# A change to a kernel

A Trainium2 kernel in Tile. Each change is traced through the code before it is run; then its result is given, and at the end why.

## The inputs

From the reference program:

~~~python
D_MODEL = 1024
BATCH = 1
SEQ = 256
DEPTH = 2
CHUNK = 64
SB_BLOCK = 128
EPS = 1e-6
GLA_HEADS = 4
GLA_HEAD_K = 64
GLA_HEAD_V = 128
GLA_DK = GLA_HEADS * GLA_HEAD_K
GLA_DV = GLA_HEADS * GLA_HEAD_V
GLA_GATE_RANK = 16
GLA_GATE_NORMALIZER = 16.0
SB_HEADS = 8
SB_HEAD_DIM = 64
SB_D = SB_HEADS * SB_HEAD_DIM
MIX_WIDTH = GLA_DV + SB_D
IN_WIDTH = 2 * GLA_DK + 2 * GLA_DV + GLA_GATE_RANK + 3 * SB_D
CONV_WIDTH = 31
D_FF = -(-8 * D_MODEL // (3 * 256)) * 256
N_EVEN = (DEPTH + 1) // 2
N_ODD = DEPTH // 2
DEPTH_2 = 1
RET_HEADS = 4
RET_QK_DIM = 256
RET_V_DIM = 256
RET_QK = RET_HEADS * RET_QK_DIM
RET_V = RET_HEADS * RET_V_DIM
POOL_WINDOWS = (2, 4, 8, 16)
POOL_GROUPS = 4
POOL_GROUP_DIM = 256
POOL_WIDTH = POOL_GROUPS * POOL_GROUP_DIM
N_BRANCH = 2
IN_WIDTH_2 = 2 * RET_QK + 2 * RET_V + POOL_WIDTH + N_BRANCH * D_MODEL
D_FF_2 = 2816
ROPE_BASE = 10000.0
NORM_EPS = 1e-6
FFN_RES_WEIGHT = 0.5
_drawn_inputs = setup_inputs
def setup_inputs(seed=0):
    out = dict(first_inputs(seed))
    for name, value in second_inputs(seed + 1).items():
        if name != "x":
            out[name + "_2"] = value
    return out
def setup_inputs(seed=0):
    import zlib
    import numpy as np
    out = dict(_drawn_inputs(seed))
    spreads = {}
    factors = {'hy_sb_q_norm': 4.607,
     'hy_sb_k_norm': 5.044,
     'cv_b_pw1': 5.343,
     'cv_ln_b': 5.667,
     'cv_b_pw2': 3.514,
     'norm_ffn1_2': 8.0,
     'norm_mix_2': 5.706,
     'gate_bias_2': 8.0,
     'pool_scale_2': 25.351,
     'norm_ffn2_2': 29.088,
     'norm_final_2': 8.269}
    for name, (base, spread) in spreads.items():
        noise = np.random.default_rng([zlib.crc32(name.encode()), seed]).standard_normal(out[name].shape)
        drawn = base * np.exp(spread * noise) if base else spread * noise
        out[name] = __import__('jax').numpy.asarray(drawn.astype(out[name].dtype))
    for name, factor in factors.items():
        out[name] = (out[name] * factor).astype(out[name].dtype)
    return out
~~~

## The kernel

This version passes the check below. Parts that the changes do not touch are left out, as marked.

~~~python
from contextlib import ExitStack
import numpy as np
import concourse.bass as bass
import concourse.tile as tile
from concourse import mybir
from concourse._compat import with_exitstack
F32 = mybir.dt.float32
F32R = mybir.dt.float32r
I32 = mybir.dt.int32
AF = mybir.ActivationFunctionType
ALU = mybir.AluOpType
PSUM = bass.MemoryType.PSUM
P = 128
T = 256
D = 1024
KT = D // P
DFF = 2816
NF = DFF // P
CW = 31
PAD = CW - 1
EPS = 1e-6
CH = 2048
POOL_WINDOWS = (2, 4, 8, 16)
NK = 272
KG_AT = 4
NRAW = 3
NPART = 14
PW = 512
VEC = {}
# ... lines 30 to 38 left out
NV = _at
CST = {}
# ... lines 41 to 44 left out
NCST = _at
# ... lines 46 to 55 left out
    def put(name, v):
        a, n = CST[name]
        c[:, a:a + n] = v
    put("ident", np.eye(P))
    put("ntri", -(i[:, None] > i[None, :]).astype(f))
    same = (i[:, None] // 64) == (i[None, :] // 64)
# ... lines 62 to 64 left out
    def put2(name, v):
        a, n = CST2[name]
        c2[:, a:a + n] = np.asarray(v).reshape(P, n)
    half = 128
# ... lines 69 to 75 left out
    same = (s_ // 64) == (t_ // 64)
# ... lines 77 to 93 left out
def two_blocks(ctx: ExitStack, tc, xT, wall, wkg, vec, cst, cst2, gate2, out):
    nc = tc.nc
    const = ctx.enter_context(tc.tile_pool(name="const", bufs=1))
    wraw = ctx.enter_context(tc.tile_pool(name="wraw", bufs=NRAW))
    whl = ctx.enter_context(tc.tile_pool(name="whl", bufs=NPART))
    big = ctx.enter_context(tc.tile_pool(name="big", bufs=20))
    tmp = ctx.enter_context(tc.tile_pool(name="tmp", bufs=2))
    hid = ctx.enter_context(tc.tile_pool(name="hid", bufs=4))
    pacc = ctx.enter_context(tc.tile_pool(name="pacc", bufs=1, space=PSUM))
    pwk = ctx.enter_context(tc.tile_pool(name="pwk", bufs=4, space=PSUM))
    ctx.enter_context(tc.manual_schedule())
    uid = [0]
    def nm(s):
        uid[0] += 1
        return f"{s}_{uid[0]}"
    BUFS = {"h": 5, "xs": 8, "keep": 4, "c2": 4, "big": 20}
    def b512(s, dt=F32, tag="big"):
        return big.tile([P, 512], dt, tag=tag, name=nm(s), bufs=BUFS[tag])
    def t512(s, dt=F32):
        return tmp.tile([P, 512], dt, tag="t512", name=nm(s), bufs=6)
    def t384(s, n=384):
        return tmp.tile([P, 384], F32, tag="t384", name=nm(s), bufs=6)[:, :n]
    def small(s, n, dt=F32):
        return tmp.tile([P, n], dt, tag=f"sm_{s}{n}", name=nm(s))
    def ps512(s):
        return pwk.tile([P, 512], F32, tag="wk", name=nm(s))
    def acc512(i):
        return pacc.tile([P, 512], F32, tag=f"acc{i}", name=nm(f"acc{i}"))
    def v3(ap, a):
        return ap.rearrange("p (a t) -> p a t", a=a)
    def half(i):
        return slice(i * T, i * T + T)
    def mm(o, a, b, start, stop, skip=False):
        nc.tensor.matmul(o, a, b, start=start, stop=stop, skip_group_check=skip)
    def lowpart(lo, x, hi):
        nc.vector.tensor_tensor(lo, x, hi.bitcast(F32), ALU.subtract)
    sides = []
    def side(g):
        sides.append(g)
    def tick(feed=None):
        for g in list(sides):
            if next(g, sides) is sides:
                sides.remove(g)
        if feed is None:
            feed = 4 if len(ws.out) - ws.taken < 6 else 3 if ws.extra else 2
        ws.feed(feed)
    class Weights:
        def __init__(self):
            self.chunks = []
            n = 0
            for i in range(wall.shape[0]):
                if i == KG_AT:
                    for j in range(2):
                        self.chunks.append((wkg[:, j * 4 * NK:(j + 1) * 4 * NK], NK))
                self.chunks.append((wall[i], PW))
            self.parts = [(c, j) for c in range(len(self.chunks)) for j in range(4)]
            self.raw, self.out, self.freed, self.taken = [], [], set(), 0
            self.ring, self.more, self.extra, self.cap, self.apart = [], [], 0, None, ()
            self.low = nc.vector
        def dma(self):
            src, w = self.chunks[len(self.raw)]
            raw = wraw.tile([P, CH], F32, tag="raw", name=nm("raw"))
            nc.sync.dma_start(raw[:, :4 * w], src)
            self.raw.append(raw)
        def room(self):
            n = len(self.out)
            return n < len(self.parts) and (n in self.apart or self.own() or self.lent())
        def own(self):
            return len(self.ring) < NPART or self.ring[-NPART] in self.freed
        def lent(self):
            return sum(i not in self.freed for i in self.more[-self.extra:]) < self.extra if self.extra else False
        def make(self):
            assert self.room(), len(self.out)
# ... lines 167 to 169 left out
            if len(self.out) not in self.apart and self.own():
                self.ring.append(len(self.out))
                hi, lo = (whl.tile([P, PW], F32R, tag=t, name=nm(t))[:, :w] for t in ("hi", "lo"))
            else:
                if len(self.out) not in self.apart:
                    self.more.append(len(self.out))
                hi, lo = (b512(t, F32R)[:, :w] for t in ("hi", "lo"))
            nc.scalar.activation(hi, raw, AF.Copy)
            self.low.tensor_tensor(lo, raw, hi.bitcast(F32), ALU.subtract)
            self.out.append((hi, lo))
            if j == 3 and len(self.raw) < len(self.chunks):
                self.dma()
        def feed(self, n):
            while n > 0 and self.room() and not (self.cap and len(self.out) >= self.cap):
                self.make()
                n -= 1
        def take(self, n=1):
            ids = list(range(self.taken, self.taken + n))
            self.taken += n
            while len(self.out) < self.taken:
                self.make()
            return ids
        def free(self, ids):
            self.freed.update(ids)
    ws = Weights()
    class Cols:
        def __init__(self, width=256, n=4):
            self.ids, self.w, self.n = [], width, n
        def at(self, k, c, n):
            per = KT // self.n
            while len(self.ids) <= k // per:
                self.ids += ws.take()
            hi, lo = ws.out[self.ids[k // per]]
            o = (k % per) * self.w + c
            return hi[:, o:o + n], lo[:, o:o + n]
        def free(self):
            ws.free(self.ids)
    xh = [None] * KT
    xl = [None] * KT
    def fm(o, ch, c, ks=range(KT), skip=False, first=True):
        for k in ks:
            wh, wl = ch.at(k, c, P)
            mm(o, wh, xh[k], first and k == 0, False, skip)
            mm(o, wh, xl[k], False, False, skip)
            mm(o, wl, xh[k], False, k == KT - 1, skip)
    def tm(o, ch, tt, n, ks=range(KT), skip=False, first=True):
        ts = slice(tt * P, tt * P + P)
        for k in ks:
            wh, wl = ch.at(k, 0, n)
            mm(o, xh[k][:, ts], wh, first and k == 0, False, skip)
            mm(o, xl[k][:, ts], wh, False, False, skip)
            mm(o, xh[k][:, ts], wl, False, k == KT - 1, skip)
    class KGemm:
        def __init__(self, order, rhs, done, tail=4, halves=None):
            self.acc, self.halves = None, halves
            self.order, self.rhs, self.done, self.tail = order, rhs, done, tail
            self.ids = {}
        def take(self, i):
            if i not in self.ids:
                self.ids[i] = ws.take(2)
        def one(self, i, d):
            if self.acc is None:
                self.acc = [acc512(b) for b in range(4)]
            self.take(i)
            wh, wl = ws.out[self.ids[i][d // 4]]
            h, l = self.rhs(self.order[i])
            o = self.acc[d // 2][:, half(d % 2)]
            cs = slice((d % 4) * P, (d % 4) * P + P)
            last = i == len(self.order) - 1
            mm(o, wh[:, cs], h, i == 0 and d % 2 == 0, False, True)
            mm(o, wh[:, cs], l, False, False, True)
            mm(o, wl[:, cs], h, False, last, True)
        def step(self, i):
            if i < len(self.order) - self.tail:
                for d in range(8):
                    self.one(i, d)
                ws.free(self.ids[i])
                tick()
        def finish(self):
            n = len(self.order)
            a = n - self.tail
            for b in range(2):
                for i in range(a, n - 1):
                    for d in (2 * b, 2 * b + 1):
                        self.one(i, d)
                tick(8 - len(ws.out) + ws.taken)
            for b in range(4):
                todo = [(i, d) for i in range(n - 1 if b < 2 else a, n) for d in (2 * b, 2 * b + 1)]
                if self.halves and b == 3:
                    todo.sort(key=lambda x: x[1])
                for i, d in todo:
                    self.one(i, d)
                    if self.halves and b == 3 and i == n - 1:
                        self.halves(d, self.acc[b])
                if self.halves and b == 3:
                    return
                if b % 2:
                    ws.free([self.ids[i][b // 2] for i in range(a, n)])
                self.done(b, self.acc[b])
                tick(8 - len(ws.out) + ws.taken)
        def run(self, late=0):
            for i in range(late):
                for d in range(6):
                    self.one(i, d)
            for i in range(late):
                for d in (6, 7):
                    self.one(i, d)
                ws.free(self.ids[i])
            if late:
                tick()
            for i in range(late, len(self.order) - self.tail):
                self.step(i)
            self.finish()
    vecs = const.tile([P, NV], F32, name="vecs")
    csts = const.tile([P, NCST], F32, name="csts")
    g2 = const.tile([17, 256], F32, name="g2")
    h = [b512(f"h{b}", tag="h") for b in range(4)]
    nc.sync.dma_start(h[0], xT[:, 0:512])
    nc.scalar.dma_start(vecs[:, :8], vec[:, :8])
    raw, src = wraw.tile([P, CH], F32, tag="raw", name=nm("raw")), ws.chunks[0][0]
    ws.raw.append(raw)
    for b in range(4):
        if b:
            nc.sync.dma_start(h[b], xT[:, b * 512:b * 512 + 512])
        nc.sync.dma_start(raw[:, b * 512:b * 512 + 512], src[:, b * 512:b * 512 + 512])
    for _ in range(NRAW - 1):
        ws.dma()
    nc.gpsimd.dma_start(csts, cst)
    nc.gpsimd.dma_start(g2, gate2)
    nc.gpsimd.dma_start(vecs[:, 8:], vec[:, 8:])
    ones = const.tile([P, P], F32, name="ones")
    nc.vector.memset(ones, 1.0)
    neg1 = const.tile([P, P], F32, name="neg1")
    nc.vector.memset(neg1, -1.0)
    nmean = const.tile([P, P], F32, name="nmean")
    nc.vector.memset(nmean, -4.0 / D)
    def vcol(name, i):
        a, n = VEC[name]
        return vecs[:, a + i:a + i + 1]
    def cs(name):
        a, n = CST[name]
        return csts[:, a:a + n]
    ident = cs("ident")
    def rsqrt(s, n, tag):
        t = small(tag, 9 * n)
# ... lines 315 to 325 left out
    def diagonal(col):
        dg = t384("rowdiag", T)
        for tt in range(2):
            nc.vector.tensor_scalar(dg[:, tt * P:tt * P + P], ident, col[:, tt:tt + 1], None, ALU.mult)
        return dg
    def rows_mm(dg):
        ps = ps512("rows")
        mm(ps[:, :T], ones, dg, True, True)
        return ps
    def row_tile():
        return tmp.tile([P, 1, T], F32, tag="rows", name=nm("rows"), bufs=4)
    class Norm:
        def __init__(self, gain):
            self.gain, self.acc, self.row, self.col = gain, None, None, None
        def high(self, b):
            a = b512("xh", F32R, "xs")
            for i in range(2):
                k = 2 * b + i
                nc.scalar.activation(a[:, half(i)], h[b][:, half(i)], AF.Copy, scale=vcol(self.gain, k))
                xh[k] = a[:, half(i)]
        def low(self, b):
            c = b512("xl", F32R, "xs")
            for i in range(2):
                k = 2 * b + i
                nc.vector.scalar_tensor_tensor(c[:, half(i)], h[b][:, half(i)], vcol(self.gain, k), xh[k].bitcast(F32), ALU.mult, ALU.subtract)
                xl[k] = c[:, half(i)]
        def squares(self, b):
            sq = t512("sq")
            nc.scalar.activation(sq, h[b], AF.Square)
            for i in range(2):
                if i or self.acc is not None:
                    n = t384("sqacc", T)
                    nc.vector.tensor_tensor(n, self.acc, sq[:, half(i)], ALU.add)
                    self.acc = n
                else:
                    self.acc = sq[:, :T]
        def cols(self, more=()):
            ps = ps512("ssq")
            parts = [self.acc, *more]
            for i, x in enumerate(parts):
                for tt in range(2):
                    mm(ps[:, tt:tt + 1], x[:, tt * P:tt * P + P], ones[:, 0:1], i == 0 and tt == 0, i == len(parts) - 1, True)
            s = small("ssq", 2)
            nc.vector.tensor_scalar(s, ps[:, 0:2], 1.0 / D, EPS, ALU.mult, ALU.add)
            self.col = rsqrt(s, 2, "n")
        def finish(self, before=2, wait=3):
            for _ in range(before):
                yield
            if self.col is None:
                self.cols()
            dg = diagonal(self.col)
            for _ in range(wait):
                yield
            ps = rows_mm(dg)
            r = row_tile()
            nc.scalar.activation(r[:, 0], ps[:, :T], AF.Copy)
            self.row = r
    def residual(norm, scale=1.0, bias=None):
        def done(b, acc):
            n = b512("h", tag="h")
            if bias is not None:
                for i in range(2):
                    s = half(i)
                    nc.vector.scalar_tensor_tensor(n[:, s], acc[:, s], vcol(bias, 2 * b + i), h[b][:, s], ALU.add, ALU.add)
            elif scale == 1.0:
                nc.vector.tensor_tensor(n, acc, h[b], ALU.add)
            else:
                nc.vector.scalar_tensor_tensor(n, acc, scale, h[b], ALU.mult, ALU.add)
            h[b] = n
            norm.high(b)
            if b:
                norm.low(b - 1)
            if b > 1:
                norm.squares(b - 2)
            if b == 3:
                norm.low(3)
                norm.squares(2)
                norm.squares(3)
        return done
    def bc(r, n):
        return r.to_broadcast([P, n, T])
    def ahead(outs, then):
        chs = []
        for _, ch, _, _ in outs:
            if ch not in chs:
                ch.at(KT - 1, 0, P)
                chs.append(ch)
        n = len(outs) // 2
        for ks in (range(0, 4), range(4, 6), range(6, KT)):
            for i in range(2):
                for o, ch, c, first in outs[n * i:n * i + n]:
                    fm(o, ch, c, ks, True, first)
                if i:
                    for ch in chs:
# ... lines 420 to 423 left out
    def ffn(norm, done, halves=None):
        hs = {}
        g = KGemm(list(range(NF)), lambda k: hs[k], done, halves=halves)
        def evac(f, ps):
            while norm.row is None:
                yield
            gu = t512("gu")
            nc.vector.tensor_tensor(v3(gu, 2), v3(ps, 2), bc(norm.row, 2), ALU.mult)
            sg = t384("sg", T)
            nc.scalar.activation(sg, gu[:, :T], AF.Silu)
            if f < NF - 1:
                yield
            hf = t384("hf", T)
            nc.vector.tensor_tensor(hf, sg, gu[:, T:], ALU.mult)
            a = hid.tile([P, PAD + T], F32R, tag="hidh", name=nm("hidh"))[:, :T]
            c = hid.tile([P, PAD + T], F32R, tag="hidl", name=nm("hidl"))[:, :T]
            nc.scalar.activation(a, hf, AF.Copy)
            lowpart(c, hf, a)
            hs[f] = (a, c)
        side(norm.finish())
        for f2 in range(NF // 2):
            gate, up = Cols(), Cols()
            if f2 == 0:
                ps = [acc512(0), acc512(1)]
                ahead([(ps[i][:, half(x)], ch, i * P, x == 0) for i in range(2) for x, ch in enumerate((gate, up))],
                      lambda: [side(evac(i, ps[i])) for i in range(2)])
                continue
            for i in range(2):
                f = 2 * f2 + i
                ps = ps512("gu")
                fm(ps[:, :T], gate, i * P)
                if i:
                    gate.free()
                tick()
                fm(ps[:, T:], up, i * P)
                if i:
                    up.free()
                side(evac(f, ps))
                tick()
                if f == 3:
                    g.step(0)
                if f > 2:
                    g.step(f - 2)
        g.finish()
    norm = Norm("mix_norm0")
# ... lines 469 to 473 left out
    def finish0():
        for b in range(4):
            norm.squares(b)
        yield
        norm.cols()
    side(finish0())
    def tokens(then, interleaved=False):
        ch, ps = Cols(), ps512("tm")
        if interleaved:
            for k in range(KT):
# ... lines 484 to 488 left out
            tick()
        else:
            tm(ps[:, half(0)], ch, 0, 256)
            tick()
# ... lines 493 to 496 left out
    def scaled(ps, dst, func=AF.Copy):
        for tt in range(2):
            nc.scalar.activation(dst[tt], ps[:, half(tt)], func, scale=norm.col[:, tt:tt + 1])
    sqk, ss, qk = [None] * 4, [small("ssq16", 16), small("ssk16", 16)], [None] * 4
    def sb_in(j):
        def then(ps):
            while norm.col is None:
                yield
            q = b512("sbq")
            scaled(ps, [q[:, :T], q[:, T:]])
            sq = t512("sbsq")
            nc.scalar.activation(sq, q, AF.Square)
            o = 8 * (j % 2)
            nc.vector.tensor_reduce(ss[j // 2][:, o:o + 8], sq.rearrange("p (g d) -> p g d", d=64), mybir.AxisListType.X, ALU.add)
            sqk[j] = q
            yield
# ... lines 513 to 515 left out
            if j == 1:
                nc.vector.tensor_scalar(sm, ss[0], 1.0, 64.0 * EPS, ALU.mult, ALU.add)
            else:
                nc.vector.tensor_scalar(sm, ss[1], 1.0 / 64, EPS, ALU.mult, ALU.add)
            rs = rsqrt(sm, 16, f"sb{j}")
            qn = []
            for x in (j - 1, j):
                n = t512("sbqn")
                nc.vector.tensor_tensor(
                    n.rearrange("p (g d) -> p g d", d=64), sqk[x].rearrange("p (g d) -> p g d", d=64),
                    rs[:, 8 * (x % 2):8 * (x % 2) + 8].rearrange("p (g o) -> p g o", o=1).to_broadcast([P, 8, 64]), ALU.mult)
                qn.append(n)
            yield
            for x in (j - 1, j):
                yield
                ps = ps512("sbT")
                for ft in range(2):
                    for tt in range(2):
                        a = ft * T + tt * P
                        nc.tensor.transpose(ps[:, a:a + P], qn[x % 2][:, tt * T + ft * P:tt * T + ft * P + P], ident)
                qf = b512("sbqf")
                nc.scalar.activation(qf, ps, AF.Copy, scale=vcol("q_norm" if j < 2 else "k_norm", 0))
                qk[x] = qf
        return then
# ... lines 540 to 545 left out
    def diag_blocks(x):
        d = x.rearrange("p (a b) -> p a b", b=128)[:, 0:3:2, :]
        nc.gpsimd.affine_select(out=d, in_=d, compare_op=ALU.is_ge, fill=0.0, base=-1, pattern=[[0, 2], [1, 128]], channel_multiplier=-1)
    def stick():
        while qk[3] is None:
            yield
        st, osp = {}, []
# ... lines 553 to 566 left out
        def logs(hd):
            z, l = st[hd]
            sp = t384("sbsp")
            nc.vector.scalar_tensor_tensor(sp, z[:, :384], 0.0, l, ALU.max, ALU.add)
            ls = t384("sbls")
            nc.vector.scalar_tensor_tensor(ls, z[:, :384], 0.0, l, ALU.min, ALU.subtract)
            diag_blocks(sp)
            st[hd] = (sp, ls)
        def weights(hd):
            sp, ls = st[hd]
            c = acc512(2)
            mm(c[:, 0:256], cs("ntri"), sp[:, 0:256], True, False)
            mm(c[:, 128:256], neg1, sp[:, 256:384], False, True)
            mm(c[:, 256:384], cs("ntri"), sp[:, 256:384], True, True)
            ar = t384("sbar")
            nc.vector.tensor_tensor(ar, c[:, :384], ls, ALU.add)
            w = t384("sbw")
            nc.scalar.activation(w, ar, AF.Exp)
            diag_blocks(w)
            st[hd] = w
        def values(hd):
# ... lines 588 to 590 left out
            o, w = st["o"], st.pop(hd)
            mm(o[r0:r0 + 64, 0:256], sv[0][:, hd * 64:hd * 64 + 64], w[:, 0:256], True, False)
            mm(o[r0:r0 + 64, 128:256], sv[1][:, hd * 64:hd * 64 + 64], w[:, 256:384], False, True)
            if r0:
                if pr % 2 == 0:
                    osp[:] = [b512("osbh", F32R, "keep"), b512("osbl", F32R, "keep")]
                oh, ol = (t[:, half(pr % 2)] for t in osp)
                nc.scalar.activation(oh, o[:, :T], AF.Copy)
                lowpart(ol, o[:, :T], oh)
                osb.append((oh, ol))
        for t in range(11):
            if t >= 3:
# ... lines 603 to 612 left out
    G = {}
# ... lines 614 to 616 left out
    def gla(kps):
# ... lines 618 to 625 left out
        nc.gpsimd.memset(glT, 1.0)
        ps = ps512("glT")
        for tt in range(2):
            mm(ps[:16, tt * P:tt * P + P], gl[:, tt * 16:tt * 16 + 16], ident, True, True)
        nc.scalar.activation(glT[:16], ps[:16, :T], AF.Copy)
        yield
        z = ps512("gz")
        for tt in range(2):
            mm(z[:, half(tt)], glT[:17, tt * P:tt * P + P], g2, True, True)
        a = t512("ga")
        nc.scalar.activation(a, z, AF.Abs)
        e = t512("ge")
        nc.scalar.activation(e, a, AF.Exp, scale=-1.0)
        l = t512("gl")
        nc.scalar.activation(l, e, AF.Ln, bias=1.0)
        la = b512("la")
        nc.vector.scalar_tensor_tensor(la, z, 0.0, l, ALU.min, ALU.subtract)
        yield
        dps = ps512("gd")
        for tt in range(2):
            mm(dps[:, half(tt)], cs("m16"), la[:, half(tt)], True, True)
        ed = t512("ged")
        nc.scalar.activation(ed, dps, AF.Exp)
        aps = ps512("gae")
        for ft in range(2):
            for tt in range(2):
                o = ft * 4 + tt * 2
                mm(aps[:, o:o + 2], la[:, tt * T + ft * P:tt * T + ft * P + P], cs("ind16"), True, True)
        ae = small("ae", 8)
        nc.scalar.activation(ae, aps[:, :8], AF.Exp)
# ... lines 656 to 661 left out
        for pr in range(2):
            u2 = [ps512("gu"), ps512("gu")]
            u = [u2[n % 2][:, (n // 2) * P:(n // 2) * P + P] for n in range(4)]
            for n in range(4):
# ... lines 666 to 672 left out
            for n in range(1, 4):
                nc.vector.scalar_tensor_tensor(s[:, n * P:n * P + P], s[:, n * P - P:n * P], ae[:, pr * 4 + n:pr * 4 + n + 1],
                                               u[n], ALU.mult, ALU.add)
            st.append(s)
            yield
        while "gq" not in G:
            yield
        gq = G["gq"]
        ops, ssg = [], small("ssg", 8)
        for tt in range(2):
            o2 = [ps512("go"), ps512("go")]
            for hd in range(4):
                pr, r0 = hd // 2, 64 * (hd % 2)
# ... lines 686 to 689 left out
            os_ = b512("gos")
            sq = t512("gsq")
            for x in range(2):
                nc.scalar.activation(v3(os_, 4)[:, x:4:2, :], v3(o2[x][:, :T], 2), AF.Copy)
                nc.scalar.activation(v3(sq, 4)[:, x:4:2, :], v3(o2[x][:, :T], 2), AF.Square)
            nc.vector.tensor_reduce(ssg[:, tt * 4:tt * 4 + 4], sq.rearrange("p (g d) -> p g d", d=P), mybir.AxisListType.X, ALU.add)
            ops.append(os_)
            yield
        smg = small("smg", 8)
# ... lines 699 to 707 left out
    for tt in range(2):
        ps = ps512("kg")
        tm(ps[:, :NK], ch, tt, NK)
        kps.append(ps)
        if tt == 0:
            tick()
# ... lines 714 to 716 left out
    def into(dst, j, count, func=AF.Copy):
        def then(ps):
            scaled(ps, [dst[tt][:, half(j)] for tt in range(2)], func)
            count[0] += 1
            yield
        return then
# ... lines 723 to 728 left out
    def gq_out(ps):
        gq = b512("gq")
        nc.vector.scalar_tensor_tensor(v3(gq, 2), v3(ps, 2), 0.125, bc(norm.row, 2), ALU.mult, ALU.mult)
        G["gq"] = gq
        yield
# ... lines 734 to 766 left out
    norm = Norm("ffn_norm0")
# ... lines 768 to 773 left out
    NPE = [16] * 4
    NMAX = max(NPE)
    M0WAIT = 4
    NFEED = 4
    w0 = VEC["w_dw"][0]
    wtap = vecs[:, w0:w0 + KT * CW].rearrange("p (c k) -> p c k", k=CW)[:, :, :NMAX]
    wdh = const.tile([P, KT, NMAX], F32R, name="wdh")
    wdl = const.tile([P, KT, NMAX], F32R, name="wdl")
    nc.scalar.activation(wdh, wtap, AF.Copy)
    lowpart(wdl, wtap, wdh)
    def diags(c, ds, pause):
        for q in range(0, NPE[c // 2], 4):
            n = min(4, NPE[c // 2] - q)
            tag = "xs" if c == 6 else "big"
            dh, dl = b512("diagh", F32R, tag), b512("diagl", F32R, tag)
            for t in range(n):
# ... lines 790 to 799 left out
    def more_diags(c, pause=0):
        ready[c] = []
        side(diags(c, ready[c], pause))
    def first_diags():
        for c in range(2):
            for _ in range(15):
                yield
            more_diags(c, 4)
    side(first_diags())
    nn = Norm("mix_norm1")
    ffn(norm, residual(nn))
    norm = nn
    nc.scalar.preload_act_table_set("sigmoid_and_others")
# ... lines 813 to 818 left out
    L = {"taps": 0, "joined": 0, "m0": False, "stats": 0}
    m0row = row_tile()
    sums = ps512("sums")
    queue = []
    def drain(us):
        while queue and us > 0:
            cost, fn = queue.pop(0)
            fn()
            us -= cost
    def unit(us):
        for _ in range(1):
            tick()
        drain(us - L.pop("spent", 0.0))
    def glu(c, ps):
        while norm.row is None:
            yield
        ag = t512("ag")
        nc.vector.tensor_tensor(v3(ag, 2), v3(ps, 2), bc(norm.row, 2), ALU.mult)
        sg = t384("sg", T)
# ... lines 838 to 843 left out
        a = hid.tile([P, PAD + T], F32R, tag="hidh", name=nm("uh"))
        l = hid.tile([P, PAD + T], F32R, tag="hidl", name=nm("ul"))
# ... lines 846 to 856 left out
    def tap(c, k):
        a = w0 + c * CW + k
        return vecs[:, a:a + 1]
    def chain(j):
        while L["taps"] < j or (j == 2 and not L["m0"]):
            yield
        L["taps"] += 1
        acc = [acc512(0), acc512(1)]
        def one(i, k):
            c = 2 * j + i
            u, o = U[c][0], acc[i][:, :T]
            x = u[:, k:k + T]
            if k == NPE[j] and j < 2:
                nc.vector.tensor_scalar(o, x, tap(c, k), vcol("b_dw", c), ALU.mult, ALU.add)
            elif k == CW - 1:
                nc.vector.scalar_tensor_tensor(v1[j][:, half(i)], x, tap(c, k), o, ALU.mult, ALU.add)
            else:
                nc.vector.scalar_tensor_tensor(o, x, tap(c, k), m0row[:, 0] if k == NPE[j] else o, ALU.mult, ALU.add)
        def last():
            side(join(j))
        v1[j] = t512("cv1")
        for k in range(NPE[j], CW):
            for i in range(2):
                queue.append((0.4, lambda i=i, k=k: one(i, k)))
        queue.append((0.0, last))
    def join(j):
        x = b512("cv", tag="keep")
        v[j] = x
        sq = t512("sq")
        for i in range(2):
            while 2 * j + (i if j == 3 else 1) not in cv:
                yield
            c, sl = 2 * j + i, half(i)
            if j < 2:
                nc.vector.tensor_tensor(x[:, sl], cv[c][:, sl], v1[j][:, sl], ALU.add)
            else:
                nc.vector.scalar_tensor_tensor(x[:, sl], cv[c][:, sl], vcol("b_dw", c), v1[j][:, sl], ALU.add, ALU.add)
            if j == 3:
                nc.scalar.activation(sq[:, sl], x[:, sl], AF.Square)
                if i == 0:
                    yield
        if j == 3:
            while L["stats"] < 3:
                yield
            for i in range(2):
                for n, src in enumerate((x, sq)):
                    for tt in range(2):
                        o = 2 * n + tt
                        mm(sums[:, o:o + 1], src[:, i * T + tt * P:i * T + tt * P + P], ones[:, 0:1], False, i == 1, True)
            L["stats"] += 1
            return
        L["joined"] += 1
        if j == 0:
            for _ in range(M0WAIT):
                yield
            ps = ps512("m0")
            for n in range(2):
                mm(ps[:, :T], nmean, x[:, half(n)], n == 0, n == 1)
            nc.scalar.activation(m0row[:, 0], ps[:, :T], AF.Copy)
            L["m0"] = True
        if j < 2:
            while not L["m0"]:
                yield
            nc.gpsimd.tensor_tensor(v3(x, 2), v3(x, 2), bc(m0row, 2), ALU.add)
        yield
        nc.scalar.activation(sq, x, AF.Square)
        yield
        while L["stats"] != j:
            yield
        for n, src in enumerate((x, sq)):
            if j == 0:
                tot[n] = row_tile()[:, 0]
                nc.gpsimd.tensor_tensor(tot[n][:, :T], src[:, :T], src[:, T:], ALU.add)
            else:
                for i in range(2):
                    nc.gpsimd.tensor_tensor(tot[n][:, :T], tot[n][:, :T], src[:, half(i)], ALU.add)
# ... lines 933 to 937 left out
        for n in range(2):
            for tt in range(2):
                o = 2 * n + tt
                mm(sums[:, o:o + 1], tot[n][:, tt * P:tt * P + P], ones[:, 0:1], o == 0, False, True)
    tot = {}
    def pe_taps(j):
        ps, npe = acc512(2 + j % 2), NPE[j]
        for i in range(2):
            c = 2 * j + i
            if c == KT - 1:
                ps = ps512("taps")
            o = ps[:, half(i)]
            ds = ready[c]
            u, a, l = U[c]
            for k in range(npe):
                dh, dl = ds[2 * (k // 4)], ds[2 * (k // 4) + 1]
                s = slice((k % 4) * P, (k % 4) * P + P)
                mm(o, dh[:, s], a[:, k:k + T], k == 0, False)
                mm(o, dh[:, s], l[:, k:k + T], False, False)
                mm(o, dl[:, s], a[:, k:k + T], False, k == npe - 1)
                if k == npe // 2 - 1:
                    unit(npe * 0.163)
# ... lines 960 to 964 left out
    for j in range(4):
        ca, cg = Cols(), Cols()
        if j == 0:
            ps = [acc512(0), acc512(1)]
            ahead([(ps[i][:, half(x)], ch, i * P, x == 0) for i in range(2) for x, ch in enumerate((ca, cg))],
                  lambda: [side(glu(i, ps[i])) for i in range(2)])
            continue
        for i in range(2):
            c = 2 * j + i
            ps = ps512("pw1")
            fm(ps[:, :T], ca, i * P)
            if i:
# ... lines 977 to 986 left out
        if j:
            pe_taps(j - 1)
    while 7 not in U:
        unit(1.0)
    pe_taps(3)
# ... lines 992 to 1004 left out
    def centre(k):
        if k < KT:
            centred[k] = t384("lnn", T)
            nc.vector.tensor_tensor(centred[k], v[k // 2][:, half(k % 2)], mrow[:, :T], ALU.subtract)
    def ln_out(k):
        n = t384("lnn2", T)
        nc.vector.tensor_tensor(n, centred[k], rrow[:, :T], ALU.mult)
        y = t384("lny", T)
        nc.scalar.activation(y, n, AF.Silu, bias=vcol("ln_b", k), scale=vcol("ln_g", k))
        if k % 2 == 0:
            yt[k // 2] = b512("yh", F32R), b512("yl", F32R)
        a, c = (x[:, half(k % 2)] for x in yt[k // 2])
        nc.scalar.activation(a, y, AF.Copy)
        ys[k] = y
        yy[k] = (a, c)
# ... lines 1020 to 1027 left out
    norm = Norm("ffn_norm1")
    KGemm(list(range(KT)), lambda k: yy[k], residual(norm, bias="b_pw2")).run()
    nn = Norm("norm_ffn1")
    ws.extra = 8
    ffn(norm, residual(nn))
    norm = nn
    nn = Norm("norm_mix")
    c2 = []
    def load_c2():
        t = b512("c2", tag="c2")
        i = len(c2)
        nc.gpsimd.dma_start(t, cst2[:, i * 512:i * 512 + 512])
        c2.append(t)
    for i in range(4):
        load_c2()
    ffn(norm, residual(nn, scale=0.5))
    norm = nn
    ws.extra = 0
    cosT, sinT = c2[0][:, 0:256], c2[0][:, 256:512]
    def c2cols(a, n):
        assert a // 512 == (a + n - 1) // 512
        return c2[a // 512][:, a % 512:a % 512 + n]
    def pieces(a, n):
        cut = min(n, (a // 512 + 1) * 512 - a)
        return [(x0, x1, c2cols(a + x0, x1 - x0)) for x0, x1 in ((0, cut), (cut, n)) if x1 > x0]
    rt = []
    def turn():
        while norm.row is None:
            yield
        rc, rsn = row_tile(), row_tile()
        rt[:] = [rc, rsn]
        nc.vector.tensor_tensor(rc[:, 0], norm.row[:, 0], cosT, ALU.mult)
        nc.vector.tensor_tensor(rsn[:, 0], norm.row[:, 0], sinT, ALU.mult)
        G["turn"] = True
# ... lines 1062 to 1064 left out
    def rope_out(j, ps):
        while "turn" not in G:
            yield
        m1, m2 = t512("rp1"), t512("rp2")
        nc.vector.tensor_tensor(v3(m1, 2), v3(ps, 2), bc(rt[0], 2), ALU.mult)
        nc.vector.tensor_tensor(v3(m2, 2), v3(ps, 2), bc(rt[1], 2), ALU.mult)
        yield
        o = b512("rope")
        nc.vector.tensor_tensor(o[:, :T], m1[:, :T], m2[:, T:], ALU.subtract)
        nc.vector.tensor_tensor(o[:, T:], m2[:, :T], m1[:, T:], ALU.add)
        rope[j] = o
    def features(then):
        ch, ps = Cols(), ps512("fm")
        for m in range(2):
            fm(ps[:, half(m)], ch, m * P)
            if m == 0:
                tick()
        ch.free()
        side(then(ps))
        tick()
    first = [(acc512(j), Cols()) for j in range(2)]
    ahead([(ps[:, half(m)], ch, m * P, m == 0) for ps, ch in first for m in range(2)],
          lambda: [side(rope_out(j, first[j][0])) for j in range(2)])
    for j in range(2, 8):
        features(lambda ps, j=j: rope_out(j, ps))
    def retain(hd):
        q, k, v = rope[hd], rope[4 + hd], rv[hd]
        s = ps512("rs")
        for dk in range(2):
            mm(s[:, :256], k[:, dk * T:dk * T + P], q[:, half(dk)], dk == 0, dk == 1)
# ... lines 1095 to 1099 left out
        yield
        o = ps512("ro")
        mm(o[:, :256], sd[:, 0:128], v[:, :256], True, True)
        mm(o[:, 256:], sd[:, 128:256], v[:, :256], True, False)
        mm(o[:, 256:], sd[:, 256:384], v[:, 256:], False, True)
        os_ = b512("ros")
        nc.scalar.activation(os_, o, AF.Copy)
        sq = t512("sq")
        nc.scalar.activation(sq, o, AF.Square)
        sr = small("sr", 2)
        nc.vector.tensor_reduce(sr, v3(sq, 2), mybir.AxisListType.X, ALU.add)
        yield
        sr2 = small("sr2", 2)
# ... lines 1113 to 1117 left out
    def rv_out(j, ps):
        v = b512("rv")
        scaled(ps, [v[:, :T], v[:, T:]])
        rv[j] = v
        yield
        side(retain(j))
    def ret_out(hd, ps):
        sg = t512("rsg")
        scaled(ps, [sg[:, :T], sg[:, T:]], AF.Silu)
        while hd not in rn:
            yield
        os_, r = rn[hd]
        og = t512("rog")
        for tt in range(2):
            sl = half(tt)
            nc.vector.scalar_tensor_tensor(og[:, sl], os_[:, sl], r[:, tt:tt + 1], sg[:, sl], ALU.mult, ALU.mult)
        yield
        ps = ps512("roT")
        for dv in range(2):
            for tt in range(2):
# ... lines 1138 to 1142 left out
        for i in range(2):
            rett.append((a[:, half(i)], c[:, half(i)]))
    for j in range(4):
        tokens(lambda ps, j=j: rv_out(j, ps))
    for hd in range(4):
        tokens(lambda ps, hd=hd: ret_out(hd, ps))
    gates = []
    def gate_out(j, ps):
        gr = t512("gr")
        nc.vector.tensor_tensor(v3(gr, 2), v3(ps, 2), bc(norm.row, 2), ALU.mult)
        gs = b512("gate")
        for m in range(2):
            nc.scalar.activation(gs[:, half(m)], gr[:, half(m)], AF.Sigmoid, bias=vcol("gate_bias", 2 * j + m))
        gates.append(gs)
        yield
    for j in range(4):
        features(lambda ps, j=j: gate_out(j, ps))
    m0 = [None] * 4
    def done0(b, acc):
        m0[b] = b512("m0", tag="keep")
        nc.vector.tensor_tensor(m0[b], acc, gates[b], ALU.mult)
    while len(rett) < 8 or len(gates) < 4:
        tick()
    ws.apart = range(ws.taken + 24, ws.taken + 28)
    KGemm(list(range(KT)), lambda k: rett[k], done0).run()
    pout, pw = [], []
    def pool_out(g, ps):
        p = t512("pt")
        scaled(ps, [p[:, :T], p[:, T:]])
        yield
        ps = ps512("pool")
        pc = pieces(CST2["band"][0] + g * 384, 384)
        cuts = []
        for x0, x1, d in pc:
            for y0, y1, tt in ((0, 256, 0), (256, 384, 1)):
                z0, z1 = max(x0, y0), min(x1, y1)
                if z1 > z0:
                    cuts.append((z0, z1, tt, d[:, z0 - x0:z1 - x0]))
        for ft in range(2):
            for n, (z0, z1, tt, d) in enumerate(cuts):
                o = ft * T - tt * P
                mm(ps[:, o + z0:o + z1], p[:, tt * T + ft * P:tt * T + ft * P + P], d, n == 0, n == len(cuts) - 1, True)
        x, y = t512("plh", F32R), t512("pll", F32R)
        nc.scalar.activation(x, ps, AF.Copy)
        lowpart(y, ps, x)
        yield
        while not pw:
            yield
        wh, wl = ws.out[pw[g]]
        ps = ps512("pmx")
        for m in range(2):
            o = ps[:, half(m)]
            for k in range(2):
                w0_ = k * 256 + m * P
                sl = half(k)
                mm(o, wh[:, w0_:w0_ + P], x[:, sl], k == 0, False)
                mm(o, wh[:, w0_:w0_ + P], y[:, sl], False, False)
                mm(o, wl[:, w0_:w0_ + P], x[:, sl], False, k == 1)
        ws.free([pw[g]])
        a, c = b512("poh", F32R), b512("pol", F32R)
        for m in range(2):
            sl = half(m)
            sc = vcol("pool_scale", 2 * g + m)
            nc.scalar.activation(a[:, sl], ps[:, sl], AF.Copy, scale=sc)
            nc.vector.scalar_tensor_tensor(c[:, sl], ps[:, sl], sc, a[:, sl].bitcast(F32), ALU.mult, ALU.subtract)
            pout.append((a[:, sl], c[:, sl]))
    for g in range(4):
        tokens(lambda ps, g=g: pool_out(g, ps))
        if g == 1:
            pw += ws.take(4)
    for j in range(4, 8):
        features(lambda ps, j=j: gate_out(j, ps))
    mg = {}
    def done1(b, acc):
        t = t512("mg1")
        nc.vector.tensor_tensor(t, acc, gates[4 + b], ALU.mult)
        u = t512("mg2")
        nc.vector.tensor_tensor(u, t, m0[b], ALU.add)
        a, c = b512("mgh", F32R), b512("mgl", F32R)
        nc.scalar.activation(a, u, AF.Copy)
        lowpart(c, u, a)
        for i in range(2):
            mg[2 * b + i] = (a[:, half(i)], c[:, half(i)])
    while len(pout) < 8 or len(gates) < 8:
        tick()
    KGemm(list(range(KT)), lambda k: pout[k], done1).run()
    norm = Norm("norm_ffn2")
    KGemm(list(range(KT)), lambda k: mg[k], residual(norm)).run(2)
    last, hg = Norm(None), []
    ws.extra = 8
    def gained(b, n, g, i):
        nc.scalar.activation(g[:, half(i)], n[:, half(i)], AF.Copy, scale=vcol("norm_final", 2 * b + i))
    def done(b, acc):
        n, g = b512("h", tag="h"), b512("hg")
        nc.vector.scalar_tensor_tensor(n, acc, 0.5, h[b], ALU.mult, ALU.add)
        h[b] = n
        last.squares(b)
        for i in range(2):
            gained(b, n, g, i)
        hg.append(g)
    ends = []
    def halves(d, acc):
        i = d % 2
        if i == 0:
            ends[:] = [b512("h", tag="h"), t512("sq"), b512("hg")]
        n, sq, g = ends
        nc.vector.scalar_tensor_tensor(n[:, half(i)], acc[:, half(i)], 0.5, h[3][:, half(i)], ALU.mult, ALU.add)
        nc.scalar.activation(sq[:, half(i)], n[:, half(i)], AF.Square)
        gained(3, n, g, i)
        if i:
            hg.append(g)
    ffn(norm, done, halves)
    last.cols([ends[1][:, half(i)] for i in range(2)])
    ps = rows_mm(diagonal(last.col))
    frow = ps[:, :T].rearrange("p (a t) -> p a t", a=1)
    for b in range(4):
        o = b512("out")
        nc.vector.tensor_tensor(v3(o, 2), v3(hg[b], 2), bc(frow, 2), ALU.mult)
        (nc.sync, nc.scalar)[b % 2].dma_start(out[:, b * 512:b * 512 + 512], o)
def lay_out(a):
    f = np.float32
    chunks = []
    def cols(w, c0):
        chunks.append(w[:, c0:c0 + 256].reshape(KT, P, 256).transpose(1, 0, 2).reshape(P, CH))
    def rowsof(w, order=None):
        k = w.reshape(-1, P, D)
        order = range(len(k)) if order is None else order
        order = list(order)
        for i in range(0, len(order), 2):
            chunks.append(k[order[i:i + 2]].transpose(1, 0, 2).reshape(P, CH))
    def ffn(g, u, d):
        dk = d.reshape(NF, P, D)
        nd = 0
        for f2 in range(NF // 2):
            cols(g, f2 * 256)
            cols(u, f2 * 256)
            while nd // 2 <= f2 - 1:
                chunks.append(dk[nd:nd + 2].transpose(1, 0, 2).reshape(P, CH))
                nd += 2
        while nd < NF:
            chunks.append(dk[nd:nd + 2].transpose(1, 0, 2).reshape(P, CH))
            nd += 2
    w = a["hy_w_in"][0]
    for c0 in (1552, 1808, 2064, 2320, 2576, 2832, 512, 768, 0, 1024, 1280):
        cols(w, c0)
    kg = np.concatenate([w[:, 256:512], w[:, 1536:1552]], axis=1)
    wkg = np.ascontiguousarray(kg.reshape(KT, P, 272).transpose(1, 0, 2).reshape(P, KT * 272))
    rowsof(a["hy_w_out"][0], [4, 5, 6, 7, 0, 1, 2, 3])
    ffn(a["ffn_w_gate"][0], a["ffn_w_up"][0], a["ffn_w_down"][0])
    w = a["cv_w_pw1"][0]
    for j in range(4):
        cols(w, 256 * j)
        cols(w, D + 256 * j)
    rowsof(a["cv_w_pw2"][0])
    ffn(a["ffn_w_gate"][1], a["ffn_w_up"][1], a["ffn_w_down"][1])
    w = a["ffn1_w_in_2"][0]
    ffn(w[:, :DFF], w[:, DFF:], a["ffn1_w_out_2"][0])
    w = a["w_in_2"][0]
    for j in range(12):
        cols(w, 256 * j)
    for j in (12, 13, 14, 15, 20, 21, 22, 23):
        cols(w, 256 * j)
    rowsof(a["w_ret_up_2"][0])
    pool = a["pool_w_2"][0].reshape(4, 2, P, 256).transpose(2, 0, 1, 3).reshape(P, CH)
    for j in (16, 17, None, 18, 19, 24, 25, 26, 27):
        if j is None:
            chunks.append(pool)
        else:
            cols(w, 256 * j)
    rowsof(a["w_pool_up_2"][0])
    rowsof(a["w_out_2"][0])
    w = a["ffn2_w_in_2"][0]
    ffn(w[:, :DFF], w[:, DFF:], a["ffn2_w_out_2"][0])
    wall = np.stack(chunks)
    vec = np.zeros((P, NV), f)
    def put(name, v):
        c, n = VEC[name]
        vec[:, c:c + n] = v
    def col(v):
        return v.reshape(-1, P).T
# ... lines 1323 to 1337 left out
    put("q_norm", np.tile(a["hy_sb_q_norm"][0], 2)[:, None])
    put("k_norm", np.tile(a["hy_sb_k_norm"][0], 2)[:, None])
# ... lines 1340 to 1344 left out
def kernel(**inputs):
    import concourse.bacc as _bacc
    from concourse.bass_utils import run_bass_kernel_spmd as _run
    arrays = lay_out({k: np.asarray(v) for k, v in inputs.items()})
    nc = _bacc.Bacc("TRN2", target_bir_lowering=False, num_devices=1)
    args = {
        name: nc.dram_tensor(f"in_{name}", a.shape, mybir.dt.from_np(a.dtype), kind="ExternalInput").ap()
        for name, a in arrays.items()
    }
    out = nc.dram_tensor("out_0", (P, KT * T), F32, kind="ExternalOutput").ap()
# ... lines 1355 to 1360 left out
~~~

## The check

Each version is built for the chip and then run in the instruction-level simulator with its race detector on. The run must end, and the outputs must be finite and agree with the reference within bounds. A version can fail by a data race, a semaphore race, a deadlock, NaN or inf, wrong values, a read of memory that it has not written, or a refusal by the build. The simulator fills memory that was never written with NaN and refuses most reads of bytes that still belong to an earlier tile. Tile gives a tile its slot at its first write; tiles of one tag take their slots in the order in which the code first writes them, while other ready work may be reordered; a deadlock over slots is found when the kernel is built.

## Change 1, to the kernel above

~~~diff
--- before.py
+++ after.py
@@ -221,7 +221,7 @@
             mm(o, xh[k][:, ts], wl, False, k == KT - 1, skip)
     class KGemm:
         def __init__(self, order, rhs, done, tail=4, halves=None):
-            self.acc, self.halves = None, halves
+            self.acc, self.halves, self.rest = None, halves, None
             self.order, self.rhs, self.done, self.tail = order, rhs, done, tail
             self.ids = {}
         def take(self, i):
@@ -233,10 +233,12 @@
             self.take(i)
             wh, wl = ws.out[self.ids[i][d // 4]]
             h, l = self.rhs(self.order[i])
-            o = self.acc[d // 2][:, half(d % 2)]
+            o, first = self.acc[d // 2][:, half(d % 2)], i == 0 and d % 2 == 0
+            if d == 7 and self.rest is not None:
+                o, first = self.rest[:, :T], i == len(self.order) - self.tail
             cs = slice((d % 4) * P, (d % 4) * P + P)
             last = i == len(self.order) - 1
-            mm(o, wh[:, cs], h, i == 0 and d % 2 == 0, False, True)
+            mm(o, wh[:, cs], h, first, False, True)
             mm(o, wh[:, cs], l, False, False, True)
             mm(o, wl[:, cs], h, False, last, True)
         def step(self, i):
@@ -248,21 +250,24 @@
         def finish(self):
             n = len(self.order)
             a = n - self.tail
+            if self.halves:
+                self.halves[0](self.acc[3])
+                self.rest = ps512("rest")
             for b in range(2):
                 for i in range(a, n - 1):
                     for d in (2 * b, 2 * b + 1):
                         self.one(i, d)
                 tick(8 - len(ws.out) + ws.taken)
             for b in range(4):
-                todo = [(i, d) for i in range(n - 1 if b < 2 else a, n) for d in (2 * b, 2 * b + 1)]
-                if self.halves and b == 3:
-                    todo.sort(key=lambda x: x[1])
-                for i, d in todo:
-                    self.one(i, d)
-                    if self.halves and b == 3 and i == n - 1:
-                        self.halves(d, self.acc[b])
-                if self.halves and b == 3:
+                if b == 3 and self.halves:
+                    for d in (6, 7):
+                        for i in range(a, n):
+                            self.one(i, d)
+                        self.halves[d - 5](self.rest if d == 7 else self.acc[3])
                     return
+                for i in range(n - 1 if b < 2 else a, n):
+                    for d in (2 * b, 2 * b + 1):
+                        self.one(i, d)
                 if b % 2:
                     ws.free([self.ids[i][b // 2] for i in range(a, n)])
                 self.done(b, self.acc[b])
@@ -1240,19 +1245,16 @@
         for i in range(2):
             gained(b, n, g, i)
         hg.append(g)
-    ends = []
-    def halves(d, acc):
-        i = d % 2
-        if i == 0:
-            ends[:] = [b512("h", tag="h"), t512("sq"), b512("hg")]
-        n, sq, g = ends
-        nc.vector.scalar_tensor_tensor(n[:, half(i)], acc[:, half(i)], 0.5, h[3][:, half(i)], ALU.mult, ALU.add)
-        nc.scalar.activation(sq[:, half(i)], n[:, half(i)], AF.Square)
-        gained(3, n, g, i)
-        if i:
-            hg.append(g)
-    ffn(norm, done, halves)
-    last.cols([ends[1][:, half(i)] for i in range(2)])
+    n3, sq3, g3 = b512("h3", tag="keep"), b512("sq3", tag="keep"), b512("hg", tag="keep")
+    def split(acc):
+        nc.vector.scalar_tensor_tensor(n3[:, half(1)], acc[:, half(1)], 0.5, h[3][:, half(1)], ALU.mult, ALU.add)
+    def end(i, o, old):
+        nc.vector.scalar_tensor_tensor(n3[:, half(i)], o, 0.5, old, ALU.mult, ALU.add)
+        nc.scalar.activation(sq3[:, half(i)], n3[:, half(i)], AF.Square)
+        gained(3, n3, g3, i)
+    ffn(norm, done, (split, lambda acc: end(0, acc[:, :T], h[3][:, :T]), lambda acc: end(1, acc[:, :T], n3[:, half(1)])))
+    hg.append(g3)
+    last.cols([sq3[:, half(i)] for i in range(2)])
     ps = rows_mm(diagonal(last.col))
     frow = ps[:, :T].rearrange("p (a t) -> p a t", a=1)
     for b in range(4):
~~~

### Trace

1. Hunks in order.
   - `KGemm.__init__` gains `self.rest = None`.
   - `one` sends d = 7 to `self.rest[:, :T]` once `rest` exists, with start at `i == len(order) - tail`.
   - `finish` calls `halves[0](acc[3])` first, then makes `rest` from pool `pwk`, tag `wk`. The b loop is rewritten, with a separate b == 3 branch.
   - At the end, `n3`, `sq3`, `g3` are [128, 512] fp32 on tag `keep` (4 slots), replacing tiles on `h`, `t512` and `big`. The `split` and `end` functions replace `halves`, and `last.cols` reads `sq3`.

2. Do the other KGemm users change? They pass `halves=None`, so `rest` stays None, d = 7 still goes to `acc[3]`, and the start is `i == 0 and d % 2 == 0` as before. The new b loop visits `range(n - 1 if b < 2 else a, n)` and d in (2b, 2b+1), the order of the old `todo` list. Nothing differs for them.

3. The last ffn: NF = 22, tail = 4, a = 18. Steps 0..17 are emitted by `g.step(f - 2)`; f = 3 gives steps 0 and 1, f = 19 gives step 17, and f = 20, 21 give 18 and 19, which the `if` in `step` drops. So at `finish`, `acc[3]` half 1 holds contributions 0..17 of d = 7, and half 0 those of d = 6.

4. `split` computes n3[256:512] = 0.5·acc[3][256:512] + h[3][256:512]. Is h[3] still the old residual? `done` runs for b = 0, 1, 2 only, and writes `h[b]`; b == 3 returns without it. `split` runs earlier still, so h[3] is the old residual, as it is in the lambda for `end(0)`.

5. Reading `acc[3]` half 1 before any stop flag: is that a fault? Those columns were written by the matmuls of i = 0..17, so no unwritten bytes are read. Every matmul in `one` passes skip True. The Trainium skill's PSUM page says the hardware allows a synchronised read of a partial sum in the middle of a group. The passing code also reads columns without a stop of their own: `weights` starts c[:, 0:256] with stop False, stops only 128:256, then reads c[:, :384]. That one does close its group somewhere, so it is weaker support; the skip flag is the stronger line.

6. Is that read ordered with the PE? It depends on the step 17 matmuls (RAW). The next writes into bank acc3 are the d = 6 matmuls at b == 3, emitted later. Tile tracks both by bank and adds the waits. No TensorE/VectorE collision in acc3 follows.

7. The written-bits: d = 6 continues at i = 18 with first = (i == 0 and ...) = False, so the bits of half 0 remain set and the sum goes on adding. The VectorE read changes no bits. Does the start on `rest` clear them? `rest` is a `pwk` bank, and live tiles never share a bank; 4 acc banks plus 4 wk banks make 8. The bits of acc3 stay.

8. `rest`: at i = 18, `first` is `i == 22 - 4`, true, on the wh·h matmul only. The following two add. i = 19, 20 add; i = 21 ends with stop. Its columns 0:256 hold contributions 18..21, exactly what `split` did not take. Could d = 7 at i ≥ 18 be issued into `rest` before i = 18? The early loop covers b = 0, 1 (d 0..3), b = 2 covers d 4, 5, and only `for d in (6, 7)` reaches 7, with i from a upward. Nothing is counted twice or dropped.

9. The slot of `rest`: the `ps512("rest")` call is early but the first write is at b == 3. Do other wk tiles come between? `evac(20)` and `evac(21)` are past their PSUM reads: evac(20) yields once and ends on the next tick, and evac(21) runs through in its first tick. `done` allocates no PSUM. Four wk slots with the `gu` tiles already consumed leave one free. After it, `ssq` and `rows` also find slots.

10. b == 3 branch: d = 6 gives `halves[1](acc[3])`, hence `end(0, acc[:, :T], h[3][:, :T])`. d = 7 gives `halves[2](rest)`, hence `end(1, rest[:, :T], n3[:, half(1)])`. Indices 1 and 2 exist in the 3-tuple. Result: 0.5·(later) + 0.5·(earlier) + h, equal to the old value up to rounding.

11. The in-place op: output and in1 are both n3[:, 256:512] at identical addresses, with in0 in PSUM. One PSUM tensor input is legal, and the same-address overlap has no shift. The page on VectorE warns that a same-engine read-after-write is not safe without a wait; here `split` to `end(1)` is a tracked Tile dependency, so the semaphore is generated.

12. Tag `keep`: earlier holders are the osb tiles (4), `cv` (4) and `m0` (4). `m0[b]` is last read in `done1`, whose KGemm runs before the `norm_ffn2` GEMM and the ffn. `split` is the first write of `n3`, so all four slots can be free. Three tiles fit in four slots. Does anything wait on a later instruction? No `keep` tile is made afterwards. No cycle over slots arises.

13. Tags losing tiles: `h` gets three new ones instead of four, `big` one `hg` fewer, and `t512` one `sq` fewer. Pool sizes are unchanged, so there is no SBUF growth. `out` tiles on `big` come after every lent weight's last read.

14. First reads of new bytes: `sq3[:, half(i)]` is written by the Square in `end(i)`, i = 0, 1, before `last.cols`. `n3` half 0 is written in `end(0)` before its Square and `gained`. `g3` halves are written by `gained(3, n3, g3, i)` with columns 6 and 7 of `norm_final`. `hg.append(g3)` follows three appends from `done`, so g3 is hg[3].

15. Weights: the old b == 3 path also returned without freeing, and `ws.free` at b = 1 releases only parts index 0 (d 0..3). Parts index 1, used by d 4..7, stay held until the end. `tick(8 - ...)` calls are unchanged.

16. Could `split` on VectorE block the queue? It waits on step 17's matmuls, already emitted. Their inputs, `hs[17]` and the weight lows, came earlier in the same queue. No cycle.

17. Weighing: no fault was followed to a failure. The riskiest new access is `split` reading acc[3] half 1 while its group is open; the skip flag on every matmul and the dependency on step 17 close it. The forecast is a pass, with leftover doubt about how the simulator treats a mid-group read.

Verdict before the run: it passes the check (chance of passing: 90 in 100).

### Result

The version passed the check.

## Why change 1 passed

A near version deadlocked:

~~~text
DeadlockException: Deadlock detected!
Tile h_3116_16788 (needed by I-16790, InstTensorScalarPtr from kernel.py::1242) is waiting for a slot of tag 'h' of pool 'big' (bufs=5); all of that tag's slots are held by h_2666_14315, h_2668_14326, h_2673_14362, h_2678_14398, h_2694_14433.
If the tiles on a line above must be live at the same time, raise bufs= for their tag or give some of them another tag.
  line 1357, in kernel: with tile.TileContext(nc) as tc:
~~~

From that version to this one:

~~~diff
--- before.py
+++ after.py
@@ -1246,5 +1246,5 @@
             gained(b, n, g, i)
         hg.append(g)
-    n3, sq3, g3 = b512("h", tag="h"), b512("sq3"), b512("hg")
+    n3, sq3, g3 = b512("h3", tag="keep"), b512("sq3", tag="keep"), b512("hg", tag="keep")
     def split(acc):
         nc.vector.scalar_tensor_tensor(n3[:, half(1)], acc[:, half(1)], 0.5, h[3][:, half(1)], ALU.mult, ALU.add)
~~~

The riskiest place is the life of `n3`. `finish` now runs `self.halves[0](self.acc[3])` first, and `split` writes half 1 of `n3` there, so the tile takes its slot before `done` has run for blocks 0, 1 and 2. It must live until `end(1, ...)`. The rule, from the check's text and the message: a tile gets its slot at its first write, and live tiles of a tag may not exceed its bufs.

In the near version `n3` was `b512("h", tag="h")`, with `BUFS["h"]` = 5. Four slots held `h[0]` to `h[3]`; `n3` took the fifth: it is `h_2694_14433`, the only other `h` tile made between those four and the tile that `done(0)` needs. `done(0)` then needed `h_3116_16788`, written by the instruction that also reads the old `h[0]`. That slot could not be freed first, and `n3` is last used in `end(1, ...)`, whose VectorE and ScalarE instructions `tc.manual_schedule()` keeps behind those of `done(0)`, hence the deadlock.

Here `tag="keep"` with 4 slots holds `n3`, `sq3` and `g3`. The previous holders, `m0[b]`, are last read in `done1`, before this ffn. Tag `h` then has one spare slot for each `done`. The old kernel was safe because it made its fourth `h` tile in `halves`, after three `done` calls. The near diff also moves `sq3` and `g3`; the message does not name them.

The sums hold too: `rest` starts at i = 18, and `split` took contributions 0..17.

The trace in hindsight. Step 12 decided it: `n3` is first written in `split`, `keep` has four slots, and `m0` was the last holder, so three tiles fit. Recounted, 22 - 4 = 18 and 4 + 4 = 8 PSUM banks hold as well. Step 13 counts three new `h` tiles instead of four but does not ask when `n3` would take its slot on that tag, which is the fault the near version met; step 17 ranks the mid-group read above it. The pass settles that doubt for the simulator: it accepted reading `acc[3]` half 1 before a stop. No run on the chip is shown; there the Trainium skill's PSUM page allows a synchronised read of a partial sum. No deciding step rests on a left-out line.

To carry over. When a change moves a tile's first write ahead of a loop that replaces other tiles of the same tag, count the tiles live at that earlier moment, plus the one that the loop's first instruction writes while it still reads the old one, against the tag's bufs.
